# A change to a kernel

A Trainium2 kernel in Tile. Each change is traced through the code before it is run; then its result is given, and at the end why.

## The inputs

From the reference program:

~~~python
D_MODEL = 2048
BATCH = 1
SEQ = 256
DEPTH = 1
POOL_WIDTH = 1024
POOL_GROUPS = 4
POOL_WINDOWS = (2, 4, 8, 16)
POOL_GROUP_DIM = POOL_WIDTH // POOL_GROUPS
CONF_WIDTH = 1024
CONF_KERNEL = 31
SCONV_WIDTH = 1024
SCONV_KERNEL = 3
N_BRANCH = 3
OFF_POOL = POOL_WIDTH
OFF_CONF = OFF_POOL + 2 * CONF_WIDTH
OFF_SCONV = OFF_CONF + 3 * SCONV_WIDTH
D_IN = OFF_SCONV + N_BRANCH * D_MODEL
D_FF = 5504
FFN_KERNEL = 3
EPS = 1e-6
kernel_name = 'hybrid_pool_conformer_shortconv_block'
_drawn_inputs = setup_inputs
def setup_inputs(seed: int = 0) -> dict:
    key = jax.random.key(seed)
    ks = jax.random.split(key, 24)
    L, D = DEPTH, D_MODEL
    nrm = lambda k, shape, fan: jax.random.normal(k, shape, jnp.float32) * (fan ** -0.5)
    gain = lambda k, shape: 1.0 + 0.05 * jax.random.normal(k, shape, jnp.float32)
    small = lambda k, shape: 0.02 * jax.random.normal(k, shape, jnp.float32)
    return {
        'x': jax.random.normal(ks[0], (BATCH, SEQ, D), jnp.float32),
        'norm1_g': gain(ks[1], (L, D)),
        'w_in': nrm(ks[2], (L, D, D_IN), D),
        'gate_b': small(ks[3], (L, N_BRANCH * D)),
        'pool_w': nrm(ks[4], (L, POOL_GROUPS, POOL_GROUP_DIM, POOL_GROUP_DIM), POOL_GROUP_DIM),
        'pool_scale': gain(ks[5], (L, POOL_WIDTH)),
        'pool_proj': nrm(ks[6], (L, POOL_WIDTH, D), POOL_WIDTH),
        'conf_conv_w': nrm(ks[7], (L, CONF_KERNEL, CONF_WIDTH), CONF_KERNEL),
        'conf_conv_b': small(ks[8], (L, CONF_WIDTH)),
        'conf_ln_g': gain(ks[9], (L, CONF_WIDTH)),
        'conf_ln_b': small(ks[10], (L, CONF_WIDTH)),
        'conf_proj': nrm(ks[11], (L, CONF_WIDTH, D), CONF_WIDTH),
        'sconv_w': nrm(ks[12], (L, SCONV_KERNEL, SCONV_WIDTH), SCONV_KERNEL),
        'sconv_proj': nrm(ks[13], (L, SCONV_WIDTH, D), SCONV_WIDTH),
        'w_o': nrm(ks[14], (L, D, D), D),
        'norm2_g': gain(ks[15], (L, D)),
        'ffn_up': nrm(ks[16], (L, D, 2 * D_FF), D),
        'ffn_conv_w': nrm(ks[17], (L, FFN_KERNEL, 2 * D_FF), FFN_KERNEL),
        'ffn_down': nrm(ks[18], (L, D_FF, D), D_FF),
        'final_g': gain(ks[19], (D,)),
    }
def setup_inputs(seed=0):
    import zlib
    import numpy as np
    out = dict(_drawn_inputs(seed))
    spreads = {}
    factors = {'gate_b': 8.0,
     'pool_scale': 2.673,
     'conf_conv_b': 4.905,
     'conf_ln_g': 3.379,
     'conf_ln_b': 8.0,
     'norm2_g': 2.854}
    for name, (base, spread) in spreads.items():
        noise = np.random.default_rng([zlib.crc32(name.encode()), seed]).standard_normal(out[name].shape)
        drawn = base * np.exp(spread * noise) if base else spread * noise
        out[name] = __import__('jax').numpy.asarray(drawn.astype(out[name].dtype))
    for name, factor in factors.items():
        out[name] = (out[name] * factor).astype(out[name].dtype)
    return out
~~~

## The kernel

This version passes the check below.

~~~python
from collections import deque
from contextlib import ExitStack
import numpy as np
import concourse.bass as bass
import concourse.tile as tile
from concourse import mybir
from concourse.masks import make_identity
from concourse._compat import with_exitstack
F32 = mybir.dt.float32
F32R = mybir.dt.float32r
AF = mybir.ActivationFunctionType
ALU = mybir.AluOpType
PSUM = bass.MemoryType.PSUM
P = 128
S = 256
D = 2048
KD = D // P
W = 1024
KW = W // P
FF = 5504
KF = FF // P
EPS = 1e-6
CK = 31
POOL_WINDOWS = (2, 4, 8, 16)
_SIZES = (
    ("g1", KD), ("gate_b", 3 * KD), ("pool_scale", KW), ("conf_w", KW * CK), ("conf_b", KW),
    ("ln_g", KW), ("ln_b", KW), ("sconv_w", KW * 3), ("g2", KD), ("ffn_w", 2 * KF * 3),
)
VOFF, NV = {}, 0
for _n, _s in _SIZES:
    VOFF[_n] = NV
    NV += _s
@with_exitstack
def hybrid_block(ctx: ExitStack, tc, xT, x, vec, w_in, pool_w, pool_p, conf_p, sconv_p, w_o, up, down, fg, out):
    nc = tc.nc
    const = ctx.enter_context(tc.tile_pool(name="const", bufs=1))
    wp = ctx.enter_context(tc.tile_pool(name="wp", bufs=3))
    hp = ctx.enter_context(tc.tile_pool(name="hp", bufs=1))
    psg = ctx.enter_context(tc.tile_pool(name="psg", bufs=3, space=PSUM))
    psm = ctx.enter_context(tc.tile_pool(name="psm", bufs=2, space=PSUM))
    def load_raw(src):
        raw = wp.tile([P, 1024], F32, name="raw", bufs=5)
        n = 1
        for d in src.shape[1:]:
            n *= d
        v = raw[:, 0:n]
        if len(src.shape) == 3:
            v = v.rearrange("p (a b) -> p a b", a=src.shape[1])
        nc.sync.dma_start(v, src)
        return v, n
    def load_w(src, dst=None):
        raw, n = load_raw(src)
        kt = src.shape[1]
        if dst is None:
            wh = wp.tile([P, 1024], F32R, name="wh")
            wl = wp.tile([P, 1024], F32R, name="wl")
            dst = [w[:, 0:n].rearrange("p (a b) -> p a b", a=kt) for w in (wh, wl)]
        nc.scalar.copy(dst[0], raw)
        nc.vector.tensor_sub(dst[1], raw, dst[0].bitcast(F32))
        return dst
    posts = deque()
    background = deque()
    def run_posts():
        while posts:
            posts.popleft()()
    def tick(n=1):
        for _ in range(min(n, len(background))):
            background.popleft()()
    def gemm_t(src, act, nk, kt=4, ticks=0, at=1, before=None):
        ps = psg.tile([P, 2, 512], F32, name="g")
        for i, k0 in enumerate(range(0, nk, kt)):
            n = min(kt, nk - k0)
            if before is not None:
                before(k0, n)
            wh, wl = load_w(src[:, k0:k0 + n, :])
            for kk in range(n):
                for j in range(2):
                    nc.tensor.matmul(ps[:, j, :], lhsT=wh[:, kk, j * P:(j + 1) * P], rhs=act[:, k0 + kk, :],
                                     start=(k0 + kk == 0), stop=False)
            for kk in range(n):
                for j in range(2):
                    nc.tensor.matmul(ps[:, j, 0:S], lhsT=wl[:, kk, j * P:(j + 1) * P], rhs=act[:, k0 + kk, 0:S],
                                     start=False, stop=(k0 + kk == nk - 1))
            if i == at or k0 + n == nk:
                run_posts()
            tick(ticks)
        return ps
    def first_weights(src, n=2):
        return [load_w(src[:, 2 * i:2 * i + 2, :]) for i in range(n)]
    def gemm_n(src, act, nk, kt=2, ahead=(), last=None, finish=None):
        ps = psg.tile([P, 2, 512], F32, name="g")
        def products(ts, k0, wh, wl):
            n = wh.shape[1]
            for kk in range(n):
                k = k0 + kk
                for t in ts:
                    nc.tensor.matmul(ps[:, t, :], lhsT=act[:, k, t * P:(t + 1) * P], rhs=wh[:, kk, :],
                                     start=(k == 0), stop=False)
                    nc.tensor.matmul(ps[:, t, :], lhsT=act[:, k, S + t * P:S + (t + 1) * P], rhs=wh[:, kk, :],
                                     start=False, stop=False)
            for kk in range(n):
                k = k0 + kk
                for t in ts:
                    nc.tensor.matmul(ps[:, t, :], lhsT=act[:, k, t * P:(t + 1) * P], rhs=wl[:, kk, :],
                                     start=False, stop=(k == nk - 1))
        nb = nk - (8 if last is not None else 0)
        for i, k0 in enumerate(range(0, nb, kt)):
            n = min(kt, nb - k0)
            products((0, 1), k0, *(ahead[i] if i < len(ahead) else load_w(src[:, k0:k0 + n, :])))
            if i == 1:
                run_posts()
        if last is not None:
            chunks = [(k0, load_w(src[:, k0:k0 + 2, :], [last[:, o + k0 - nb:o + k0 - nb + 2, :] for o in (0, 8)]))
                      for k0 in range(nb, nk, 2)]
            for t in range(2):
                for k0, w in chunks:
                    products((t,), k0, *w)
                finish(t, ps)
        return ps
    def fold(ps, pool, out=None, scale=None, bufs=2):
        b = pool.tile([P, 2, S], F32, name="fold_b", bufs=2)
        nc.scalar.copy(b, ps[:, :, S:2 * S])
        if out is None:
            out = pool.tile([P, 2, S], F32, name="fold_o", bufs=bufs)
        nc.vector.tensor_add(out, ps[:, :, 0:S], b)
        if scale is not None:
            nc.vector.tensor_mul(out, out, scale.unsqueeze(1).broadcast_to([P, 2, S]))
        return out
    def split(dst, src):
        nc.scalar.copy(dst[:, :, 0:S], src)
        nc.vector.tensor_sub(dst[:, :, S:2 * S], src, dst[:, :, 0:S].bitcast(F32))
    def rstd_of(ss, width, name):
        r = const.tile([P, 2], F32, name=name)
        nc.vector.tensor_scalar(r, ss, 1.0 / width, EPS, op0=ALU.mult, op1=ALU.add)
        nc.gpsimd.tensor_tensor(r, r, neg_half, op=ALU.pow)
        return r
    def spread(col, dst):
        ps = psm.tile([P, 512], F32, name="m")
        bc = const.tile([P, 2, P], F32, name="bc")
        for t in range(2):
            nc.vector.tensor_scalar_mul(bc[:, t, :], ones, col[:, t:t + 1])
        for t in range(2):
            nc.tensor.matmul(ps[:, t * P:(t + 1) * P], lhsT=bc[:, t, :], rhs=ident, start=True, stop=True)
        nc.scalar.copy(dst, ps[:, 0:S])
    hT = hp.tile([P, KD, 2 * S], F32R, name="hT")
    g1 = const.tile([P, KD], F32, name="g1")
    nc.scalar.dma_start(g1, vec[:, 0:KD])
    vecs = const.tile([P, NV], F32, name="vecs")
    def V(name, i, n=1):
        o = VOFF[name] + i
        return vecs[:, o:o + n]
    ident = const.tile([P, P], F32, name="ident")
    make_identity(nc, ident)
    ones = const.tile([P, P], F32, name="ones")
    nc.gpsimd.memset(ones, 1.0)
    neg_half = const.tile([P, 2], F32, name="neg_half")
    nc.gpsimd.memset(neg_half, -0.5)
    rcount = const.tile([P, 2, 16], F32, name="rcount")
    for i in range(16):
        nc.gpsimd.memset(rcount[:, :, i:i + 1], float(np.float32(1.0) / np.float32(i + 1)))
    rstd2 = const.tile([P, S], F32, name="rstd2")
    mix = ctx.enter_context(ExitStack())
    brp = mix.enter_context(tc.tile_pool(name="brp", bufs=1))
    bA = brp.tile([P, KW, 2 * S], F32R, name="bA")
    bB = brp.tile([P, KW, 2 * S], F32R, name="bB")
    bC = brp.tile([P, KW, 2 * S], F32R, name="bC")
    mp = mix.enter_context(tc.tile_pool(name="mp", bufs=1))
    VP = S + CK - 1
    NCW = KW * (VP + S)
    cw = mp.tile([P, KD * 2 * S], F32, name="confwork", tag="M")
    vpad = cw[:, 0:KW * VP].rearrange("p (c s) -> p c s", c=KW)
    acc = cw[:, KW * VP:NCW].rearrange("p (c s) -> p c s", c=KW)
    lnp = mix.enter_context(tc.tile_pool(name="lnp", bufs=1))
    zstack = mix.enter_context(ExitStack())
    zp = zstack.enter_context(tc.tile_pool(name="zp", bufs=2))
    held = {}
    rstd1 = lnp.tile([P, S], F32, name="rstd1")
    rstd1sq = lnp.tile([P, S], F32, name="rstd1sq")
    ss1 = const.tile([P, 2], F32, name="ss1")
    def load_h(k0, n):
        raw, _ = load_raw(xT[:, k0:k0 + n, :])
        for kk in range(n):
            k = k0 + kk
            nc.scalar.activation(hT[:, k, 0:S], raw[:, kk, :], AF.Copy, scale=g1[:, k:k + 1])
            nc.vector.scalar_tensor_tensor(hT[:, k, S:2 * S], raw[:, kk, :], g1[:, k:k + 1], hT[:, k, 0:S].bitcast(F32),
                                           op0=ALU.mult, op1=ALU.subtract)
    def load_x0():
        held["x0"] = x0 = zp.tile([P, 2, D], F32, name="x0", tag="L", bufs=1)
        nc.sync.dma_start(vecs, vec)
        for t in range(2):
            nc.sync.dma_start(x0[:, t, :], x[t * P:(t + 1) * P, :])
    def row_sums(t):
        nc.scalar.activation(bB[:, 0:4, :], held["x0"][:, t, :].rearrange("p (a b) -> p a b", a=4), AF.Square,
                             accum_out=ss1[:, t:t + 1])
    def first_rstd():
        spread(rstd_of(ss1, D, "r1"), rstd1)
        nc.vector.tensor_mul(rstd1sq, rstd1, rstd1)
    def conv_tap(c, j):
        def go():
            src = vpad[:, c, j:j + S]
            w = V("conf_w", c * CK + j)
            if j == 0:
                nc.scalar.activation(acc[:, c, :], src, AF.Identity, bias=V("conf_b", c), scale=w)
            else:
                nc.vector.scalar_tensor_tensor(acc[:, c, :], src, w, acc[:, c, :], op0=ALU.mult, op1=ALU.add)
        return go
    def token_sums(src, dst):
        ps = psm.tile([P, 512], F32, name="m")
        for t in range(2):
            for c in range(KW):
                nc.tensor.matmul(ps[:, t:t + 1], lhsT=src[:, c, t * P:(t + 1) * P], rhs=ones[:, 0:1],
                                 start=(c == 0), stop=(c == KW - 1))
        nc.scalar.copy(dst, ps[:, 0:2])
    ln_sum = const.tile([P, 2], F32, name="ln_sum")
    ln_sq = const.tile([P, 2], F32, name="ln_sq")
    ln_mean = const.tile([P, 2], F32, name="ln_mean")
    ln_row = lnp.tile([P, S], F32, name="ln_row")
    ln_rrow = lnp.tile([P, S], F32, name="ln_rrow")
    def ln_1():
        token_sums(acc, ln_sum)
        nc.vector.tensor_scalar_mul(ln_mean, ln_sum, 1.0 / W)
        spread(ln_mean, ln_row)
    def ln_2(h):
        def go():
            a = acc[:, 4 * h:4 * h + 4, :]
            nc.vector.tensor_sub(a, a, ln_row.unsqueeze(1).broadcast_to([P, 4, S]))
            nc.scalar.activation(vpad[:, 4 * h:4 * h + 4, 0:S], a, AF.Square)
        return go
    def ln_3():
        token_sums(vpad, ln_sq)
        spread(rstd_of(ln_sq, W, "ln_r"), ln_rrow)
    def ln_4(h):
        def go():
            a = acc[:, 4 * h:4 * h + 4, :]
            nc.vector.tensor_mul(a, a, ln_rrow.unsqueeze(1).broadcast_to([P, 4, S]))
        return go
    def ln_5(i):
        def go():
            a = acc[:, 2 * i:2 * i + 2, :]
            sg = lnp.tile([P, 2, S], F32, name="lsig")
            for j in range(2):
                c = 2 * i + j
                nc.scalar.activation(sg[:, j, :], acc[:, c, :], AF.Sigmoid, bias=V("ln_b", c), scale=V("ln_g", c))
                nc.vector.tensor_scalar(acc[:, c, :], acc[:, c, :], V("ln_g", c), V("ln_b", c),
                                        op0=ALU.mult, op1=ALU.add)
            nc.vector.tensor_mul(a, a, sg)
            split(bB[:, 2 * i:2 * i + 2, :], a)
        return go
    OFF_CONF, OFF_SCONV = 4, 12
    def z_group(g, fn, **kw):
        ps = gemm_t(w_in[g], hT, KD, **kw)
        posts.append(lambda: fn(ps))
    def conf_val(ps):
        held["val"] = fold(ps, zp, scale=rstd1)
    def conf_gate(i):
        def go(ps):
            gte = fold(ps, zp, scale=rstd1)
            nc.scalar.activation(gte, gte, AF.Sigmoid)
            nc.vector.tensor_mul(vpad[:, 2 * i:2 * i + 2, CK - 1:VP], held["val"], gte)
            for j in range(CK):
                background.append(conv_tap(2 * i, j))
                background.append(conv_tap(2 * i + 1, j))
        return go
    nc.gpsimd.memset(vpad[:, :, 0:CK - 1], 0.0)
    for i in range(4):
        if i == 0:
            background.extend([lambda: None, load_x0, lambda: None, lambda: None, lambda: None, lambda: None,
                               lambda: row_sums(0), lambda: row_sums(1), first_rstd])
            z_group(OFF_CONF, conf_val, kt=2, ticks=1, before=load_h)
        else:
            z_group(OFF_CONF + i, conf_val, ticks=1)
        z_group(OFF_CONF + 4 + i, conf_gate(i), ticks=1)
    pl = zp.tile([P, KW, 2 * S], F32R, name="pl", tag="L", bufs=1)
    UP = S + 16
    def pool_group(i, win):
        def go(ps):
            u = zp.tile([P, 2, UP], F32, name="u", bufs=1)
            nc.gpsimd.memset(u[:, :, 0:16], 0.0)
            fold(ps, zp, out=u[:, :, 16:UP], scale=rstd1)
            cur, sh = u, 1
            while sh < win:
                nxt = zp.tile([P, 2, UP], F32, name="us", bufs=2)
                nc.vector.tensor_add(nxt[:, :, 2 * sh - 1:UP], cur[:, :, 2 * sh - 1:UP], cur[:, :, sh - 1:UP - sh])
                cur, sh = nxt, 2 * sh
            pooled = zp.tile([P, 2, S], F32, name="fold_o")
            ud = u[:, :, 16:UP]
            nc.vector.scalar_tensor_tensor(pooled, cur[:, :, 16:UP], 1.0 / win, ud, op0=ALU.mult, op1=ALU.subtract)
            n = win - 1
            nc.vector.tensor_mul(pooled[:, :, 0:n], cur[:, :, 16:16 + n], rcount[:, :, 0:n])
            nc.vector.tensor_sub(pooled[:, :, 0:n], pooled[:, :, 0:n], ud[:, :, 0:n])
            split(pl[:, 2 * i:2 * i + 2, :], pooled)
        return go
    for i, win in enumerate(POOL_WINDOWS):
        z_group(i, pool_group(i, win), ticks=1)
    def sconv_c(ps):
        held["c"] = fold(ps, zp)
    def sconv_h(ps):
        pp = zp.tile([P, 2, UP], F32, name="pp", tag="u", bufs=1)[:, :, 0:S + 2]
        hsv = fold(ps, zp)
        nc.gpsimd.memset(pp[:, :, 0:2], 0.0)
        nc.vector.tensor_mul(hsv, hsv, held["c"])
        nc.vector.tensor_mul(pp[:, :, 2:S + 2], hsv, rstd1sq.unsqueeze(1).broadcast_to([P, 2, S]))
        held["pp"] = pp
    def sconv_b(i):
        def go(ps):
            pp = held["pp"]
            bgv = fold(ps, zp, scale=rstd1)
            cv = zp.tile([P, 2, UP], F32, name="cv", tag="us")[:, :, 0:S]
            for j in range(2):
                c = 3 * (2 * i + j)
                nc.scalar.activation(cv[:, j, :], pp[:, j, 0:S], AF.Copy, scale=V("sconv_w", c))
                for q in (1, 2):
                    nc.vector.scalar_tensor_tensor(cv[:, j, :], pp[:, j, q:q + S], V("sconv_w", c + q),
                                                   cv[:, j, :], op0=ALU.mult, op1=ALU.add)
            nc.vector.tensor_mul(cv, cv, bgv)
            split(bC[:, 2 * i:2 * i + 2, :], cv)
        return go
    def pool_mix(g, ps):
        def go():
            b = zp.tile([P, 2, S], F32, name="fold_b")
            for j in range(2):
                sc = V("pool_scale", 2 * g + j)
                nc.scalar.activation(b[:, j, :], ps[:, j, S:2 * S], AF.Copy, scale=sc)
                nc.vector.scalar_tensor_tensor(b[:, j, :], ps[:, j, 0:S], sc, b[:, j, :], op0=ALU.mult, op1=ALU.add)
            split(bA[:, 2 * g:2 * g + 2, :], b)
        return go
    for i in range(4):
        z_group(OFF_SCONV + 4 + i, sconv_c, ticks=1)
        z_group(OFF_SCONV + 8 + i, sconv_h, ticks=1)
        z_group(OFF_SCONV + i, sconv_b(i), ticks=1)
        posts.append(pool_mix(i, gemm_t(pool_w[i], pl[:, 2 * i:2 * i + 2, :], 2)))
    background.append(ln_1)
    background.extend([ln_2(0), ln_2(1), ln_3, ln_4(0), ln_4(1)])
    background.extend(ln_5(i) for i in range(4))
    total = zp.tile([P, KD, S], F32, name="total", tag="L", bufs=1)
    def gate(b, n, ps):
        def go():
            sg = fold(ps, zp, scale=rstd1)
            for j in range(2):
                nc.scalar.activation(sg[:, j, :], sg[:, j, :], AF.Sigmoid, bias=V("gate_b", KD * b + 2 * n + j))
            held["sg"] = sg
        return go
    def add_branch(b, n, ps):
        def go():
            tot = total[:, 2 * n:2 * n + 2, :]
            sg = held["sg"]
            if b == 0:
                fold(ps, zp, out=tot)
                nc.vector.tensor_mul(tot, tot, sg)
            else:
                br = fold(ps, zp)
                nc.vector.tensor_mul(br, br, sg)
                nc.vector.tensor_add(tot, tot, br)
            if b == 1:
                split(held["merged"][:, 2 * n:2 * n + 2, :], tot)
        return go
    def branch(b, n, proj, act, ticks=0):
        posts.append(gate(b, n, gemm_t(w_in[24 + 8 * b + n], hT, KD, ticks=ticks)))
        posts.append(add_branch(b, n, gemm_t(proj[n], act, KW, ticks=ticks)))
    for n in range(8):
        branch(0, n, pool_p, bA, 2)
        branch(2, n, sconv_p, bC, 2)
    tick(len(background))
    held["merged"] = merged = mp.tile([P, KD, 2 * S], F32R, name="merged", tag="M")
    for n in range(8):
        branch(1, n, conf_p, bB)
    ahead = first_weights(w_o[0])
    run_posts()
    zstack.close()
    xp = ctx.enter_context(tc.tile_pool(name="x1", bufs=1, side="right"))
    x1 = xp.tile([P, 2, D], F32, name="x1")
    nc.sync.dma_start(x1, x.rearrange("(t p) d -> p t d", p=P))
    scratch = xp.tile([P, 512], F32, name="scratch")
    ss2 = const.tile([P, 2, 4], F32, name="ss2")
    sst = const.tile([P, 2], F32, name="sst")
    def residual(ps, xs, ss):
        nc.vector.tensor_add(xs, ps, xs)
        nc.scalar.activation(scratch, xs, AF.Square, accum_out=ss)
    h2 = hp.tile([P, KD, 2 * S], F32R, name="hT")
    def norm_chunk(n, ps):
        def go():
            for t in range(2):
                residual(ps[:, t, :], x1[:, t, 512 * n:512 * n + 512], ss2[:, t, n:n + 1])
            for q in range(2):
                pt = psm.tile([P, 512], F32, name="m")
                for r in range(2):
                    k = 4 * n + 2 * q + r
                    for t in range(2):
                        nc.tensor.transpose(pt[:, r * S + t * P:r * S + (t + 1) * P], x1[:, t, k * P:(k + 1) * P], ident)
                for r in range(2):
                    k = 4 * n + 2 * q + r
                    v = pt[:, r * S:(r + 1) * S]
                    nc.scalar.activation(h2[:, k, 0:S], v, AF.Copy, scale=V("g2", k))
                    nc.vector.scalar_tensor_tensor(h2[:, k, S:2 * S], v, V("g2", k), h2[:, k, 0:S].bitcast(F32),
                                                   op0=ALU.mult, op1=ALU.subtract)
        return go
    def second_rstd():
        nc.vector.reduce_sum(sst, ss2, axis=mybir.AxisListType.X)
        spread(rstd_of(sst, D, "r2"), rstd2)
    for n in range(4):
        posts.append(norm_chunk(n, gemm_n(w_o[n], merged, KD, ahead=ahead)))
        ahead = ()
    mix.close()
    fpool = ctx.enter_context(tc.tile_pool(name="fp", bufs=1))
    fa = fpool.tile([P, KF, 2 * S], F32R, name="fa")
    background.extend([lambda: None, lambda: None, second_rstd])
    with tc.tile_pool(name="up", bufs=2) as upp:
        def up_group(j, ps):
            def go():
                sp = upp.tile([P, 2, S + 2], F32, name="sp")
                nc.gpsimd.memset(sp[:, :, 0:2], 0.0)
                fold(ps, upp, out=sp[:, :, 2:S + 2], scale=rstd2)
                cv = upp.tile([P, 2, S], F32, name="cv")
                for h in range(2):
                    c = 3 * (h * KF + j)
                    nc.scalar.activation(cv[:, h, :], sp[:, h, 0:S], AF.Copy, scale=V("ffn_w", c))
                    for q in (1, 2):
                        nc.vector.scalar_tensor_tensor(cv[:, h, :], sp[:, h, q:q + S], V("ffn_w", c + q), cv[:, h, :],
                                                       op0=ALU.mult, op1=ALU.add)
                nc.scalar.activation(cv[:, 0, :], cv[:, 0, :], AF.Silu)
                nc.vector.tensor_mul(cv[:, 0, :], cv[:, 0, :], cv[:, 1, :])
                split(fa[:, j:j + 1, :], cv[:, 0:1, :])
            return go
        for j in range(KF):
            posts.append(up_group(j, gemm_t(up[j], h2, KD, at=0 if j == 0 else 1, ticks=1)))
        ahead = first_weights(down[0])
        run_posts()
    ss3 = const.tile([P, 2, 4], F32, name="ss3")
    part = const.tile([P, 2], F32, name="part")
    fin = ctx.enter_context(tc.tile_pool(name="fin", bufs=1))
    fgb = fin.tile([P, D], F32, name="fgb")
    nc.sync.dma_start(fgb, fg.broadcast_to([P, D]))
    ov = out.rearrange("(t p) d -> p t d", p=P)
    def take(n, ps):
        def go():
            for t in range(2):
                residual(ps[:, t, :], x1[:, t, 512 * n:512 * n + 512], ss3[:, t, n:n + 1])
            xs = x1[:, :, 512 * n:512 * n + 512]
            nc.vector.tensor_mul(xs, xs, fgb[:, 512 * n:512 * n + 512].unsqueeze(1).broadcast_to([P, 2, 512]))
            if n == 2:
                nc.vector.reduce_sum(part, ss3[:, :, 0:3], axis=mybir.AxisListType.X)
                nc.vector.tensor_scalar(part, part, 1.0 / D, EPS, op0=ALU.mult, op1=ALU.add)
        return go
    def finish(t, ps):
        r = const.tile([P, 1], F32, name=f"r3{t}")
        residual(ps[:, t, :], x1[:, t, 1536:D], ss3[:, t, 3:4])
        nc.vector.tensor_scalar(r, ss3[:, t, 3:4], 1.0 / D, part[:, t:t + 1], op0=ALU.mult, op1=ALU.add)
        nc.gpsimd.tensor_tensor(r, r, neg_half[:, 0:1], op=ALU.pow)
        nc.scalar.activation(x1[:, t, 0:768], x1[:, t, 0:768], AF.Copy, scale=r)
        nc.scalar.dma_start(ov[:, t, 0:768], x1[:, t, 0:768])
        nc.vector.tensor_scalar_mul(x1[:, t, 768:1536], x1[:, t, 768:1536], r)
        nc.sync.dma_start(ov[:, t, 768:1536], x1[:, t, 768:1536])
        nc.vector.scalar_tensor_tensor(x1[:, t, 1536:D], x1[:, t, 1536:D], r, fgb[:, 1536:D], op0=ALU.mult, op1=ALU.mult)
        nc.sync.dma_start(ov[:, t, 1536:D], x1[:, t, 1536:D])
    for n in range(3):
        posts.append(take(n, gemm_n(down[n], fa, KF, ahead=ahead)))
        ahead = ()
    room = hp.tile([P, 16, 512], F32R, name="hT")
    gemm_n(down[3], fa, KF, last=room, finish=finish)
def _tiles(w, width):
    k, n = w.shape
    return np.ascontiguousarray(w.reshape(k // P, P, n // width, width).transpose(2, 1, 0, 3))
def _cols(v):
    v = v.reshape(-1, v.shape[-1])
    r, c = v.shape
    return v.reshape(r, c // P, P).transpose(2, 1, 0).reshape(P, -1)
def kernel(**inputs):
    import concourse.bacc as _bacc
    import concourse.tile as _tile
    from concourse.bass_utils import run_bass_kernel_spmd as _run
    a = {k: np.asarray(v) for k, v in inputs.items()}
    x = np.ascontiguousarray(a["x"][0])
    up = a["ffn_up"][0].reshape(D, 2, KF, P).transpose(0, 2, 1, 3).reshape(D, 2 * FF)
    arrays = {
        "xT": np.ascontiguousarray(x.T.reshape(KD, P, S).transpose(1, 0, 2)),
        "x": x,
        "vec": np.ascontiguousarray(np.concatenate([_cols(v) for v in (
            a["norm1_g"][0], a["gate_b"][0], a["pool_scale"][0], a["conf_conv_w"][0], a["conf_conv_b"][0],
            a["conf_ln_g"][0], a["conf_ln_b"][0], a["sconv_w"][0], a["norm2_g"][0], a["ffn_conv_w"][0])], axis=1)),
        "w_in": _tiles(a["w_in"][0], 256),
        "pool_w": np.ascontiguousarray(a["pool_w"][0].reshape(4, 2, P, 256).transpose(0, 2, 1, 3)),
        "pool_p": _tiles(a["pool_proj"][0], 256),
        "conf_p": _tiles(a["conf_proj"][0], 256),
        "sconv_p": _tiles(a["sconv_proj"][0], 256),
        "w_o": _tiles(a["w_o"][0], 512),
        "up": _tiles(up, 256),
        "down": _tiles(a["ffn_down"][0], 512),
        "fg": np.ascontiguousarray(a["final_g"].reshape(1, D)),
    }
    nc = _bacc.Bacc("TRN2", target_bir_lowering=False, num_devices=1)
    args = [nc.dram_tensor(f"in_{k}", v.shape, mybir.dt.from_np(v.dtype), kind="ExternalInput").ap() for k, v in arrays.items()]
    args.append(nc.dram_tensor("out_0", (S, D), F32, kind="ExternalOutput").ap())
    with _tile.TileContext(nc) as tc:
        hybrid_block(tc, *args)
    r = _run(nc, [{f"in_{k}": v for k, v in arrays.items()}], core_ids=[0])
    return r.results[0]["out_0"].reshape(1, S, D)
~~~

## The check

Each version is built for the chip and then run in the instruction-level simulator with its race detector on. The run must end, and the outputs must be finite and agree with the reference within bounds. A version can fail by a data race, a semaphore race, a deadlock, NaN or inf, wrong values, a read of memory that it has not written, or a refusal by the build. The simulator fills memory that was never written with NaN and refuses most reads of bytes that still belong to an earlier tile. Tile gives a tile its slot at its first write; tiles of one tag take their slots in the order in which the code first writes them, while other ready work may be reordered; a deadlock over slots is found when the kernel is built. The race detector takes semaphore waits and drains, with what follows from them, as order. Queue order serves between TensorE's matmuls and transposes, except in the row-tile case below; on another engine it does not order a compute instruction's write after an earlier compute instruction's read, whatever the distance. It also counts as data races, when nothing orders them, two engines on one PSUM bank and 32-partition quadrant, reads included; two matmuls from different row tiles of one tiling mode into one bank and quadrant; and two Pool instructions in which different Q7 cores both read or both write the same 16 partitions, the cores being counted from each operand's start partition. A wait on an engine's compute instruction covers its earlier compute instructions. Most reads of SBUF or PSUM bytes last written under another tensor's name are refused, padding included.

## Change 1, to the kernel above

~~~diff
--- before.py
+++ after.py
@@ -1,3 +1,4 @@
+import math
 from collections import deque
 from contextlib import ExitStack
 import numpy as np
@@ -38,15 +39,14 @@
     hp = ctx.enter_context(tc.tile_pool(name="hp", bufs=1))
     psg = ctx.enter_context(tc.tile_pool(name="psg", bufs=3, space=PSUM))
     psm = ctx.enter_context(tc.tile_pool(name="psm", bufs=2, space=PSUM))
+    held = {}
     def load_raw(src):
         raw = wp.tile([P, 1024], F32, name="raw", bufs=5)
-        n = 1
-        for d in src.shape[1:]:
-            n *= d
+        n = math.prod(src.shape[1:])
         v = raw[:, 0:n]
         if len(src.shape) == 3:
             v = v.rearrange("p (a b) -> p a b", a=src.shape[1])
-        nc.sync.dma_start(v, src)
+        held["load"] = nc.sync.dma_start(v, src).ins
         return v, n
     def load_w(src, dst=None):
         raw, n = load_raw(src)
@@ -56,20 +56,26 @@
             wl = wp.tile([P, 1024], F32R, name="wl")
             dst = [w[:, 0:n].rearrange("p (a b) -> p a b", a=kt) for w in (wh, wl)]
         nc.scalar.copy(dst[0], raw)
-        nc.vector.tensor_sub(dst[1], raw, dst[0].bitcast(F32))
+        held["split"] = nc.vector.tensor_sub(dst[1], raw, dst[0].bitcast(F32)).ins
         return dst
     posts = deque()
     background = deque()
+    due = [0]
     def run_posts():
         while posts:
             posts.popleft()()
-    def tick(n=1):
-        for _ in range(min(n, len(background))):
-            background.popleft()()
-    def gemm_t(src, act, nk, kt=4, ticks=0, at=1, before=None):
+    def pause(n):
+        return [lambda: None] * n
+    def tick(n):
+        due[0] += n
+        while due[0] >= 1 and background:
+            due[0] -= 1
+            with tc.issue_after(held["split"]):
+                background.popleft()()
+    def gemm_t(src, act, nk, ticks=0, at=1, cuts=None, before=None):
         ps = psg.tile([P, 2, 512], F32, name="g")
-        for i, k0 in enumerate(range(0, nk, kt)):
-            n = min(kt, nk - k0)
+        cuts = cuts or [(k0, min(4, nk - k0)) for k0 in range(0, nk, 4)]
+        for i, (k0, n) in enumerate(cuts):
             if before is not None:
                 before(k0, n)
             wh, wl = load_w(src[:, k0:k0 + n, :])
@@ -81,27 +87,31 @@
                 for j in range(2):
                     nc.tensor.matmul(ps[:, j, 0:S], lhsT=wl[:, kk, j * P:(j + 1) * P], rhs=act[:, k0 + kk, 0:S],
                                      start=False, stop=(k0 + kk == nk - 1))
-            if i == at or k0 + n == nk:
+            tick(ticks)
+            if at is not None and i == min(at, len(cuts) - 1):
                 run_posts()
-            tick(ticks)
         return ps
     def first_weights(src, n=2):
         return [load_w(src[:, 2 * i:2 * i + 2, :]) for i in range(n)]
     def gemm_n(src, act, nk, kt=2, ahead=(), last=None, finish=None):
-        ps = psg.tile([P, 2, 512], F32, name="g")
+        if last is None:
+            ps = psg.tile([P, 2, 512], F32, name="g")
+            out = [ps[:, t, :] for t in range(2)]
+        else:
+            out = [psm.tile([P, 512], F32, name="m") for t in range(2)]
         def products(ts, k0, wh, wl):
             n = wh.shape[1]
             for kk in range(n):
                 k = k0 + kk
                 for t in ts:
-                    nc.tensor.matmul(ps[:, t, :], lhsT=act[:, k, t * P:(t + 1) * P], rhs=wh[:, kk, :],
+                    nc.tensor.matmul(out[t], lhsT=act[:, k, t * P:(t + 1) * P], rhs=wh[:, kk, :],
                                      start=(k == 0), stop=False)
-                    nc.tensor.matmul(ps[:, t, :], lhsT=act[:, k, S + t * P:S + (t + 1) * P], rhs=wh[:, kk, :],
+                    nc.tensor.matmul(out[t], lhsT=act[:, k, S + t * P:S + (t + 1) * P], rhs=wh[:, kk, :],
                                      start=False, stop=False)
             for kk in range(n):
                 k = k0 + kk
                 for t in ts:
-                    nc.tensor.matmul(ps[:, t, :], lhsT=act[:, k, t * P:(t + 1) * P], rhs=wl[:, kk, :],
+                    nc.tensor.matmul(out[t], lhsT=act[:, k, t * P:(t + 1) * P], rhs=wl[:, kk, :],
                                      start=False, stop=(k == nk - 1))
         nb = nk - (8 if last is not None else 0)
         for i, k0 in enumerate(range(0, nb, kt)):
@@ -115,8 +125,8 @@
             for t in range(2):
                 for k0, w in chunks:
                     products((t,), k0, *w)
-                finish(t, ps)
-        return ps
+                finish(t, out[t])
+        return out
     def fold(ps, pool, out=None, scale=None, bufs=2):
         b = pool.tile([P, 2, S], F32, name="fold_b", bufs=2)
         nc.scalar.copy(b, ps[:, :, S:2 * S])
@@ -153,6 +163,8 @@
     make_identity(nc, ident)
     ones = const.tile([P, P], F32, name="ones")
     nc.gpsimd.memset(ones, 1.0)
+    warm = const.tile([P, 1], F32, name="warm")
+    nc.scalar.activation(warm, ones[:, 0:1], AF.Sigmoid)
     neg_half = const.tile([P, 2], F32, name="neg_half")
     nc.gpsimd.memset(neg_half, -0.5)
     rcount = const.tile([P, 2, 16], F32, name="rcount")
@@ -173,10 +185,10 @@
     lnp = mix.enter_context(tc.tile_pool(name="lnp", bufs=1))
     zstack = mix.enter_context(ExitStack())
     zp = zstack.enter_context(tc.tile_pool(name="zp", bufs=2))
-    held = {}
     rstd1 = lnp.tile([P, S], F32, name="rstd1")
     rstd1sq = lnp.tile([P, S], F32, name="rstd1sq")
-    ss1 = const.tile([P, 2], F32, name="ss1")
+    ss1 = const.tile([P, 2, 2], F32, name="ss1")
+    sst1 = const.tile([P, 2], F32, name="sst1")
     def load_h(k0, n):
         raw, _ = load_raw(xT[:, k0:k0 + n, :])
         for kk in range(n):
@@ -184,16 +196,18 @@
             nc.scalar.activation(hT[:, k, 0:S], raw[:, kk, :], AF.Copy, scale=g1[:, k:k + 1])
             nc.vector.scalar_tensor_tensor(hT[:, k, S:2 * S], raw[:, kk, :], g1[:, k:k + 1], hT[:, k, 0:S].bitcast(F32),
                                            op0=ALU.mult, op1=ALU.subtract)
-    def load_x0():
-        held["x0"] = x0 = zp.tile([P, 2, D], F32, name="x0", tag="L", bufs=1)
-        nc.sync.dma_start(vecs, vec)
-        for t in range(2):
-            nc.sync.dma_start(x0[:, t, :], x[t * P:(t + 1) * P, :])
-    def row_sums(t):
-        nc.scalar.activation(bB[:, 0:4, :], held["x0"][:, t, :].rearrange("p (a b) -> p a b", a=4), AF.Square,
-                             accum_out=ss1[:, t:t + 1])
+    def row_sums(i):
+        t, h = divmod(i, 2)
+        raw, _ = load_raw(x[t * P:(t + 1) * P, 1024 * h:1024 * (h + 1)])
+        nc.scalar.activation(bB[:, 0:2, :], raw.rearrange("p (a b) -> p a b", a=2), AF.Square, accum_out=ss1[:, t, h:h + 1])
+    def load_vecs():
+        with tc.issue_after(held["load"]):
+            nc.sync.dma_start(vecs, vec)
+    def mean_squares():
+        nc.vector.reduce_sum(sst1, ss1, axis=mybir.AxisListType.X)
+        held["r1"] = rstd_of(sst1, D, "r1")
     def first_rstd():
-        spread(rstd_of(ss1, D, "r1"), rstd1)
+        spread(held["r1"], rstd1)
         nc.vector.tensor_mul(rstd1sq, rstd1, rstd1)
     def conv_tap(c, j):
         def go():
@@ -204,22 +218,18 @@
             else:
                 nc.vector.scalar_tensor_tensor(acc[:, c, :], src, w, acc[:, c, :], op0=ALU.mult, op1=ALU.add)
         return go
-    def token_sums(src, dst):
-        ps = psm.tile([P, 512], F32, name="m")
-        for t in range(2):
-            for c in range(KW):
-                nc.tensor.matmul(ps[:, t:t + 1], lhsT=src[:, c, t * P:(t + 1) * P], rhs=ones[:, 0:1],
-                                 start=(c == 0), stop=(c == KW - 1))
-        nc.scalar.copy(dst, ps[:, 0:2])
-    ln_sum = const.tile([P, 2], F32, name="ln_sum")
-    ln_sq = const.tile([P, 2], F32, name="ln_sq")
-    ln_mean = const.tile([P, 2], F32, name="ln_mean")
     ln_row = lnp.tile([P, S], F32, name="ln_row")
     ln_rrow = lnp.tile([P, S], F32, name="ln_rrow")
+    def channel_sum(src):
+        for h in (4, 2, 1):
+            nc.gpsimd.tensor_add(vpad[:, 0:h, 0:S], src[:, 0:h, :], src[:, h:2 * h, :])
+            src = vpad[:, :, 0:S]
+    def token_row(dst):
+        ps = psm.tile([P, 512], F32, name="m")
+        nc.tensor.matmul(ps[:, 0:S], lhsT=ones, rhs=vpad[:, 0, 0:S], start=True, stop=True)
+        nc.scalar.activation(dst, ps[:, 0:S], AF.Copy, scale=1.0 / W)
     def ln_1():
-        token_sums(acc, ln_sum)
-        nc.vector.tensor_scalar_mul(ln_mean, ln_sum, 1.0 / W)
-        spread(ln_mean, ln_row)
+        channel_sum(acc)
     def ln_2(h):
         def go():
             a = acc[:, 4 * h:4 * h + 4, :]
@@ -227,8 +237,14 @@
             nc.scalar.activation(vpad[:, 4 * h:4 * h + 4, 0:S], a, AF.Square)
         return go
     def ln_3():
-        token_sums(vpad, ln_sq)
-        spread(rstd_of(ln_sq, W, "ln_r"), ln_rrow)
+        channel_sum(vpad[:, :, 0:S])
+    def ln_mean_squares():
+        ps = psm.tile([P, 512], F32, name="m")
+        for t in range(2):
+            nc.tensor.matmul(ps[:, t:t + 1], lhsT=vpad[:, 0, t * P:(t + 1) * P], rhs=ones[:, 0:1], start=True, stop=True)
+        held["ln_r"] = rstd_of(ps[:, 0:2], W, "ln_r")
+    def ln_rstd():
+        spread(held["ln_r"], ln_rrow)
     def ln_4(h):
         def go():
             a = acc[:, 4 * h:4 * h + 4, :]
@@ -262,14 +278,17 @@
                 background.append(conv_tap(2 * i + 1, j))
         return go
     nc.gpsimd.memset(vpad[:, :, 0:CK - 1], 0.0)
-    for i in range(4):
+    for i in (0, 2, 3):
         if i == 0:
-            background.extend([lambda: None, load_x0, lambda: None, lambda: None, lambda: None, lambda: None,
-                               lambda: row_sums(0), lambda: row_sums(1), first_rstd])
-            z_group(OFF_CONF, conf_val, kt=2, ticks=1, before=load_h)
-        else:
-            z_group(OFF_CONF + i, conf_val, ticks=1)
-        z_group(OFF_CONF + 4 + i, conf_gate(i), ticks=1)
+            z_group(OFF_CONF, conf_val, before=load_h, cuts=[(0, 1), (1, 1), *((k, 2) for k in range(2, KD, 2))])
+            background.extend([*pause(1), lambda: row_sums(0), lambda: row_sums(1), lambda: row_sums(2)])
+            z_group(OFF_CONF + 4, conf_gate(0), ticks=1, at=None)
+            background.extend([lambda: row_sums(3), load_vecs, mean_squares, first_rstd])
+            z_group(OFF_CONF + 1, conf_val, ticks=1, at=3)
+            z_group(OFF_CONF + 5, conf_gate(1), ticks=1.5)
+            continue
+        z_group(OFF_CONF + i, conf_val, ticks=1.5)
+        z_group(OFF_CONF + 4 + i, conf_gate(i), ticks=1.5)
     pl = zp.tile([P, KW, 2 * S], F32R, name="pl", tag="L", bufs=1)
     UP = S + 16
     def pool_group(i, win):
@@ -291,7 +310,7 @@
             split(pl[:, 2 * i:2 * i + 2, :], pooled)
         return go
     for i, win in enumerate(POOL_WINDOWS):
-        z_group(i, pool_group(i, win), ticks=1)
+        z_group(i, pool_group(i, win))
     def sconv_c(ps):
         held["c"] = fold(ps, zp)
     def sconv_h(ps):
@@ -325,13 +344,14 @@
             split(bA[:, 2 * g:2 * g + 2, :], b)
         return go
     for i in range(4):
-        z_group(OFF_SCONV + 4 + i, sconv_c, ticks=1)
-        z_group(OFF_SCONV + 8 + i, sconv_h, ticks=1)
-        z_group(OFF_SCONV + i, sconv_b(i), ticks=1)
-        posts.append(pool_mix(i, gemm_t(pool_w[i], pl[:, 2 * i:2 * i + 2, :], 2)))
-    background.append(ln_1)
-    background.extend([ln_2(0), ln_2(1), ln_3, ln_4(0), ln_4(1)])
-    background.extend(ln_5(i) for i in range(4))
+        z_group(OFF_SCONV + 4 + i, sconv_c, ticks=1.5)
+        z_group(OFF_SCONV + 8 + i, sconv_h, ticks=1.5)
+        z_group(OFF_SCONV + i, sconv_b(i), ticks=1.5)
+        posts.append(pool_mix(i, gemm_t(pool_w[i], pl[:, 2 * i:2 * i + 2, :], 2, at=None)))
+    background.extend([ln_1, *pause(6), lambda: token_row(ln_row), *pause(1), ln_2(0), *pause(1), ln_2(1), *pause(1),
+                       ln_3, *pause(6), ln_mean_squares, *pause(1), ln_rstd, *pause(1), ln_4(0), *pause(1), ln_4(1)])
+    for i in range(4):
+        background.extend([*pause(1), ln_5(i)])
     total = zp.tile([P, KD, S], F32, name="total", tag="L", bufs=1)
     def gate(b, n, ps):
         def go():
@@ -380,7 +400,7 @@
     def norm_chunk(n, ps):
         def go():
             for t in range(2):
-                residual(ps[:, t, :], x1[:, t, 512 * n:512 * n + 512], ss2[:, t, n:n + 1])
+                residual(ps[t], x1[:, t, 512 * n:512 * n + 512], ss2[:, t, n:n + 1])
             for q in range(2):
                 pt = psm.tile([P, 512], F32, name="m")
                 for r in range(2):
@@ -394,16 +414,18 @@
                     nc.vector.scalar_tensor_tensor(h2[:, k, S:2 * S], v, V("g2", k), h2[:, k, 0:S].bitcast(F32),
                                                    op0=ALU.mult, op1=ALU.subtract)
         return go
+    def second_mean_squares():
+        nc.vector.reduce_sum(sst, ss2, axis=mybir.AxisListType.X)
+        held["r2"] = rstd_of(sst, D, "r2")
     def second_rstd():
-        nc.vector.reduce_sum(sst, ss2, axis=mybir.AxisListType.X)
-        spread(rstd_of(sst, D, "r2"), rstd2)
+        spread(held["r2"], rstd2)
     for n in range(4):
         posts.append(norm_chunk(n, gemm_n(w_o[n], merged, KD, ahead=ahead)))
         ahead = ()
     mix.close()
     fpool = ctx.enter_context(tc.tile_pool(name="fp", bufs=1))
     fa = fpool.tile([P, KF, 2 * S], F32R, name="fa")
-    background.extend([lambda: None, lambda: None, second_rstd])
+    background.extend([*pause(1), second_mean_squares, second_rstd])
     with tc.tile_pool(name="up", bufs=2) as upp:
         def up_group(j, ps):
             def go():
@@ -434,7 +456,7 @@
     def take(n, ps):
         def go():
             for t in range(2):
-                residual(ps[:, t, :], x1[:, t, 512 * n:512 * n + 512], ss3[:, t, n:n + 1])
+                residual(ps[t], x1[:, t, 512 * n:512 * n + 512], ss3[:, t, n:n + 1])
             xs = x1[:, :, 512 * n:512 * n + 512]
             nc.vector.tensor_mul(xs, xs, fgb[:, 512 * n:512 * n + 512].unsqueeze(1).broadcast_to([P, 2, 512]))
             if n == 2:
@@ -443,7 +465,7 @@
         return go
     def finish(t, ps):
         r = const.tile([P, 1], F32, name=f"r3{t}")
-        residual(ps[:, t, :], x1[:, t, 1536:D], ss3[:, t, 3:4])
+        residual(ps, x1[:, t, 1536:D], ss3[:, t, 3:4])
         nc.vector.tensor_scalar(r, ss3[:, t, 3:4], 1.0 / D, part[:, t:t + 1], op0=ALU.mult, op1=ALU.add)
         nc.gpsimd.tensor_tensor(r, r, neg_half[:, 0:1], op=ALU.pow)
         nc.scalar.activation(x1[:, t, 0:768], x1[:, t, 0:768], AF.Copy, scale=r)
~~~

### Trace

1. The diff, in order.
- `import math`; `load_raw` uses `math.prod` and stores `held["load"]`; `load_w` stores `held["split"]`; `held` moves to the top.
- `tick` becomes a credit counter `due[0]` and issues under `tc.issue_after(held["split"])`; `pause(n)` yields no-ops.
- `gemm_t` takes `cuts`, ticks before `run_posts()`, and accepts `at=None`.
- `gemm_n` returns `out`, a list of two bank views; with `last` it takes two `psm` tiles "m".
- `warm` is a new [P,1] tile in `const`; `ss1` becomes [P,2,2], and `sst1` is new.
- `load_x0` goes; `row_sums(i)` loads `raw` tiles; `load_vecs`, `mean_squares` and `first_rstd` are separate.
- `token_sums` goes; `channel_sum` (Pool), `token_row`, `ln_mean_squares` and `ln_rstd` come.
- The conf loop, pool ticks (0), sconv ticks (1.5), the LN list, `second_mean_squares`/`second_rstd`, and the `residual` arguments change.

2. First conf groups: is `rstd1` written before `conf_val` reads it? Group CONF runs `tick(0)` eight or nine times, so `due` stays 0. Group CONF+4 has four chunks at ticks=1 and pops pause, rs0, rs1, rs2; `at=None` leaves the posts queued. Group CONF+1 pops rs3, `load_vecs`, `mean_squares`, `first_rstd` at i=0..3, and at i=3 the tick precedes `run_posts()`. So `rstd1` and `held["r1"]` exist when `conf_val(0)` and `conf_gate(0)` run. Three "g" tiles are live then, matching `bufs=3`; the fourth comes after the folds.

3. Are the `row_sums` shapes legal? `raw` is [128,1024], viewed as [P,2,512], against `bB[:, 0:2, :]` = [P,2,512]. Four calls fill ss1[t][h] for t,h in {0,1}, and `reduce_sum` gives [P,2]. All four columns are written before the reduction. The later `split` into `bB` overwrites whole pairs. `vecs` is loaded before any tap is queued, and its DMA is ordered after an already traced load, so that edge points backward only.

4. LN rework. `channel_sum(acc)`: h=4 writes vpad[0:4] from acc[0:4] and acc[4:8]; h=2 and h=1 then fold vpad in place, so vpad[:,0] holds the sum over eight chunks. Operands are SBUF, legal for Pool, and each core stays on its own 16 partitions. `token_row` multiplies by the 128×128 `ones`, giving the channel sum in every row, scaled 1/W: the mean. `ln_2` overwrites vpad later, under Tile's tracked dependencies. `ln_mean_squares` writes columns 0 and 1, each with `start=True` and no accumulation; the Trainium skill's PSUM page says such a start clears written-bits, not data, so column 0 survives. VectorE then reads PSUM, while Pool sees only SBUF tiles, `r` among them. Nothing fails here.

5. Posts with `at=None` on `pool_w`: after `sconv_b(i)`'s gemm its post waits, then `pool_mix(i)`'s is queued, and both run at i=1 of the next gemm. Live "g" tiles: three. `pl` pair 3 is written by `pool_group(3)`'s post in the first sconv gemm, before `pool_w[3]`. Slots suffice.

6. `gemm_n` with `last`: the two "m" tiles hold one bank each, and `finish(t, out[t])` receives exactly [P,512], as `residual` expects. `spread` and the transposes have finished with "m" long before. For `last=None`, `ps[t]` indexes the list and gives the same bank as before.

7. The credit counter: can credit build up while `background` is empty? `due[0] += n` runs unconditionally; only the loop tests `background`. So unused ticks are saved. A count of all ticks is needed.
- After CONF+1: `due` = 0, with 62 taps queued.
- CONF+5, +2, +6, +3, +7: five gemms × 4 × 1.5 = 30 pops. The queue never empties, since each later gate adds 62.
- Pool: 0. Sconv: 12 gemms × 6 = 72. `pool_w`: 0. Popped: 102.
- Taps in all: 4 × 62 = 248, so 146 remain.
- LN list: 1+6+1+1+1+1+1+1+1+6+1+1+1+1+1+1+1 = 27, plus 4 × 2 = 8, gives 35. Queue: 181.
- Branches 0 and 2: 16 calls, each (4 chunks + 2 chunks) × 2 = 12, total 192.

So the queue is emptied at the 181st credit and `due[0]` ends at 11. This also settles that `bB` is complete before branch 1. `tick(len(background))` is then `tick(0)`, and branch 1 uses ticks=0, so 11 remains.

8. What consumes the 11? Next comes `background.extend([*pause(1), second_mean_squares, second_rstd])`, then `gemm_t(up[0], ..., at=0, ticks=1)`. At i=0, `tick(1)` makes `due` 12. The loop pops the pause, `second_mean_squares` and `second_rstd` all in that one call, leaving 9. Only after that does `if at is not None and i == min(at, ...)` call `run_posts()`.

9. What is in `posts` then? In the `w_o` loop, `norm_chunk(n)` is appended after its gemm and run at i == 1 of the next one. So chunks 0, 1 and 2 have run, and `norm_chunk(3)` is still queued; neither `mix.close()` nor the allocation of `fa` runs it. Its `residual` is the only writer of `ss2[:, t, 3:4]`. Yet `nc.vector.reduce_sum(sst, ss2, ...)` has been traced before it, and reads all four columns. Tile orders by traced accesses, so the later write becomes a write after that read, not a source for it.

10. What do those bytes hold? `ss2` is its own tag in `const`, with `bufs=1`, and `const` is open for the whole kernel. No earlier write covers ss2[:, 0:2, 3], so they are never-written bytes filled with NaN. `sst`, `r2` and `rstd2` would follow with NaN, and every `up_group` after them. The intended spacing (pause at i=0, mean squares at i=1, rstd at i=2) would hold only with `due` below 1.

11. Remaining places. `warm` reads `ones` after its memset, tracked. The nested `issue_after` edges all point to already traced instructions, so no cycle appears. Added space is a few bytes in `const`, while x0's removal does not enlarge tag "L".

12. Weighing: one fault is certain on every schedule, since it is fixed by trace order: `second_mean_squares` reads column 3 of `ss2` before anything writes it. No earlier failure was found. The forecast is a read of never-written memory; the same fault could be reported as NaN instead, since that is what the fill yields.

Verdict before the run: it reads memory that it has not written, or goes out of bounds (chance of passing: 4 in 100).

### Result

The version read memory that it had not written, or went out of bounds.

~~~text
RuntimeError: Attempt to read data for sbuf tensor ss2_6537 (id: 966) accessed memory that's partially uninitialized
~~~

## Trying a fix

Steps 7 to 9 found this fault. `ss2_6537` is the tile `ss2`; its "partially uninitialized" part is column 3, which `norm_chunk(3)` has yet to write. The repair must drop credit when `background` is empty; doing it in `tick` covers every gemm.

~~~diff
--- before.py
+++ after.py
@@ -73,4 +73,6 @@
             with tc.issue_after(held["split"]):
                 background.popleft()()
+        if not background:
+            due[0] = 0
     def gemm_t(src, act, nk, ticks=0, at=1, cuts=None, before=None):
         ps = psg.tile([P, 2, 512], F32, name="g")
~~~

Credit is zero before `up[0]`, so the pause goes at i=0, `norm_chunk(3)` follows, then `second_mean_squares` at i=1 and `second_rstd` at i=2, ahead of `up_group(0)`. The 181 earlier pops keep their places, because the queue first loses credit when it is already empty. No tile is added. The remaining risk is a fault in the later part that the stop hid, such as the `psm` tiles of the last `gemm_n`; none is visible. Chance of passing: 90 in 100.

The patched version passed the check.

The run confirms that the credit reset cures the fault and shows no second one; it was not run on a chip. "The repair must drop credit" is too strong: eleven more pauses before `second_mean_squares` would also do. Given up is only credit carried past an empty queue, fractions included; other overlap stays. No other place needs mending.

## Why change 1 failed

The deciding rule is code order, since Tile tracks accesses as they are traced, together with the check's ban on unwritten reads.

The passing kernel carried no credit: `min(n, len(background))` discarded unused ticks, two pauses stood before `second_rstd`, and `run_posts()` came before `tick`.

A chip would sum stale bytes into `sst`, from which `rstd2` is made: harm read from the code, not run.

The trace in hindsight. Steps 7 to 9 decided it, and their counts hold on recount: 146 taps, 35 LN entries, 181 against 192, then 12 − 3 = 9.

The result settles step 12's choice between two reports: the unwritten read is reported before any NaN downstream. The patched version, which keeps the Pool channel sums, the `psm` accumulators and the `issue_after` calls, passed, which agrees with steps 4, 6 and 11 as far as the simulator goes.

To carry over. When a work queue's ticker gains a running credit, count what accrues while the queue is empty, and replay the first calls after it refills against the writers still waiting in the other queue.
